# A change to a kernel

A Trainium2 kernel in raw Bass for eight cores. Each change is traced through the code before it is run; then its result is given, and at the end why.

## The inputs

From the reference program:

~~~python
D_MODEL = 1024
BATCH = 4
SEQ = 8192
DEPTH = 4
N_A = DEPTH // 2
N_B = DEPTH - N_A
EXPAND = 2
A_WIDTH = EXPAND * D_MODEL
POOL_WINDOWS = (2, 4, 8, 16)
N_POOL_GROUPS = len(POOL_WINDOWS)
GROUP_WIDTH = A_WIDTH // N_POOL_GROUPS
HEAD_DIM = 64
N_HEADS = D_MODEL // HEAD_DIM
N_KV_HEADS = max(1, N_HEADS // 8)
GQA_GROUPS = N_HEADS // N_KV_HEADS
B_WIDTH = N_HEADS * HEAD_DIM
WINDOW = 128
BLOCK = 128
N_BUCKETS = 32
MAX_DISTANCE = 128
EPS = 1e-6
NEG_INF = -1e30
def setup_inputs(seed: int = 0) -> dict:
    key = jax.random.key(seed)
    ks = jax.random.split(key, 18)
    D, E, GW = D_MODEL, A_WIDTH, GROUP_WIDTH
    nrm = jax.random.normal
    f32 = jnp.float32
    return {
        "x": nrm(ks[0], (BATCH, SEQ, D), f32),
        "c": nrm(ks[1], (BATCH, D), f32),
        "norm_g": 1.0 + 0.05 * nrm(ks[2], (DEPTH, D), f32),
        "ada_w": 0.5 * D ** -0.5 * nrm(ks[3], (DEPTH, D, 3 * D), f32),
        "ada_b": 0.02 * nrm(ks[4], (DEPTH, 3 * D), f32),
        "a_w_in": D ** -0.5 * nrm(ks[5], (N_A, D, 2 * E), f32),
        "a_w_group": GW ** -0.5 * nrm(ks[6], (N_A, N_POOL_GROUPS, GW, GW), f32),
        "a_scale": 1.0 + 0.1 * nrm(ks[7], (N_A, E), f32),
        "a_w_out": E ** -0.5 * nrm(ks[8], (N_A, E, D), f32),
        "kv_norm_g": 1.0 + 0.05 * nrm(ks[9], (D,), f32),
        "kv_ada_w": 0.5 * D ** -0.5 * nrm(ks[10], (D, 2 * D), f32),
        "kv_ada_b": 0.02 * nrm(ks[11], (2 * D,), f32),
        "w_kv": D ** -0.5 * nrm(ks[12], (D, 2 * N_KV_HEADS * HEAD_DIM), f32),
        "b_w_in": D ** -0.5 * nrm(ks[13], (N_B, D, 2 * B_WIDTH), f32),
        "b_sinks": 0.5 * nrm(ks[14], (N_B, N_HEADS), f32),
        "b_w_out": B_WIDTH ** -0.5 * nrm(ks[15], (N_B, B_WIDTH, D), f32),
        "rel_bias": 0.5 * nrm(ks[16], (N_BUCKETS, N_HEADS), f32),
        "final_g": 1.0 + 0.05 * nrm(ks[17], (D,), f32),
    }
~~~

## The kernel

This version passes the check below. Parts that the changes do not touch are left out, as marked.

~~~python
import contextlib
import math
import numpy as np
import concourse.bass as bass
import concourse.mybir as mybir
from concourse.bass_utils import run_bass_kernel_spmd
F32 = mybir.dt.float32
BF16 = mybir.dt.bfloat16
AF = mybir.ActivationFunctionType
ALU = mybir.AluOpType
D = 1024
SEQ = 8192
NB = 4
NCORES = 8
TOK = 4096
HALO = 160
NTOK = TOK + HALO
EPS = 1e-6
NEG = -30000.0
TA = 476
NA = 9
A_T0 = [t * TA for t in range(NA)]
A_T = [min(TA, NTOK - t * TA) for t in range(NA)]
GORD = (3, 2, 1, 0)
SLOT = {3: 0, 2: 1, 1: 2, 0: 3}
WO_K = tuple(g * 4 + j for g in GORD for j in range(4))
A_ST = [(l, t) for l in range(2) for t in range(NA)]
TB = 512
# ... lines 29 to 31 left out
JOBS = {}
# ... lines 33 to 38 left out
JOB_ORDER = [JOBS[(l, t, gi)] for l, t in A_ST for gi in range(4) if (l, t, gi) in JOBS]
AD_ORDER = [("ad", 0, hp) for hp in range(6)] + [j for j in JOB_ORDER if j[0] == "ad"]
# ... lines 41 to 54 left out
def build_nc():
# ... lines 56 to 59 left out
    cT = din("cT", [128, 8])
    vecs = din("vecs", [128, 80])
    adab = din("adab", [128, 112])
    ada = din("ada", [28, 128, 4096])
# ... lines 64 to 66 left out
    wo = din("wo", [2, 2, 128, 8192])
    wkv = din("wkv", [128, 2048])
    bq = din("bq", [2, 128, 8192])
    bz = din("bz", [2, 128, 8192])
    bo = din("bo", [2, 128, 8192])
    sinks = din("sinks", [128, 32])
    ebias = din("ebias", [2, 128, 2048])
    valid = din("valid", [128, 1])
    corr = din("corr", [128, 64])
    y = nc.dram_tensor("y", [128, 8, TOK], F32, kind="ExternalOutput").ap()
    xr = nc.dram_tensor("xr", [2, 128, 8, NTOK], F32, kind="Internal").ap()
    x3 = nc.dram_tensor("x3", [128, 8, TOK], F32, kind="Internal").ap()
    uscr = nc.dram_tensor("uscr", [4, 128, 4096], BF16, kind="Internal").ap()
    MM = {}
    BANK = {}
# ... lines 82 to 85 left out
    def group(key, banks):
        MM[key] = len(MM) + 1
        if banks is None:
            return
        if banks in RINGS:
            r = RINGS[banks]
            rr[banks] += 1
            banks = (r[(rr[banks] - 1) % len(r)],)
        BANK[key] = banks[0]
        BEFORE[key] = [holder[b] for b in banks if b in holder]
        for b in banks:
            holder[b] = key
    def job_groups(job, l):
        if job[0] == "f":
            for kc in range(4):
# ... lines 101 to 116 stand in the diff
                group(("z", l, t, g, j), "a")
            if gi == 1 and nx:
# ... lines 119 to 133 stand in the diff
        attn = i >= 0
        if attn:
            group(("s", i, 0, 0), (0, 1))
            group(("s", i, 0, 1), (2, 3))
        if i - 1 >= 8:
            group(("st", "F", i - 1), "p")
        for u in range(8):
            if attn and u < 7:
                group(("s", i, u + 1, 0), (0, 1))
            if 0 <= i + 1 < NI:
                group(("q", i + 1, u), "p")
# ... lines 145 to 176 left out
    RS_F = list(A_FR) + ["halo"]
# ... lines 178 to 183 left out
    RS = tally((f, n) for f in RS_F for n in range(2))
    H_F = [(f, "h") for f in A_FR] + [("halo", "kv")]
# ... lines 186 to 190 left out
    H = tally((f, c) for f in H_F for c in range(8))
# ... lines 192 to 199 left out
    GS = tally([j[1] for j in AD_ORDER if j[2] == 3])
# ... lines 201 to 208 left out
    A_IDX = {s: n for n, s in enumerate(A_ST)}
    with contextlib.ExitStack() as st_:
        def sem(name):
            return st_.enter_context(nc.semaphore(name))
        base = (nc.sbuf_base + 31) // 32 * 32
        assert base + 212800 <= nc.sbuf_usable_end
        def at(name, off, shape, dt):
            return nc.alloc_sbuf_tensor_at(name, [128] + list(shape), dt, offset=base + off)
        W = [at("W%d" % k, 16384 * k, [8192], BF16) for k in range(6)]
# ... lines 218 to 222 left out
        sS = [at("sA", 173344, [2, 16 + TA], F32), at("sB", 177280, [2, 16 + TA], F32)]
        sz = at("sz", 181536, [8, TA], BF16)
        rs = at("rs", 189728, [512], F32)
# ... lines 226 to 235 stand in the diff
        kd = at("kd", 156288, [33, 128], BF16)
        vx = at("vx", 164736, [33, 2, 65], BF16)
        hkv = at("hkv", 173344, [8, 512], BF16)
        pT = at("pT", 181536, [4, 1024], BF16)
        hx = at("hx", 181536, [8, 128], F32)
        kvw = at("kvw", 195872, [2048], BF16)
        E = at("E", 199968, [2, 2, 1024], BF16)
        cT_sb = at("cT_sb", 208160, [8], F32)
        cact = at("cact", 208192, [8], BF16)
        vecs_sb = at("vecs_sb", 208224, [80], F32)
        adab_sb = at("adab_sb", 208544, [112], F32)
        mods = at("mods", 208992, [112], F32)
        gs = at("gs", 209440, [40], F32)
        esink = at("esink", 209600, [2, 2, 2, 4], F32)
        valid_sb = at("valid_sb", 209728, [1], F32)
        corr_sb = at("corr_sb", 209760, [64], F32)
# ... lines 252 to 259 left out
        pb = st_.enter_context(nc.psum_tensor("pb", [128, 8, 512], F32))
        s_mm = sem("s_mm")
        s_acti = sem("s_acti")
        s_sq = sem("s_sq")
        s_rs = sem("s_rs")
        s_h = sem("s_h")
# ... lines 266 to 274 left out
        s_gs = sem("s_gs")
# ... lines 276 to 281 left out
        s_kv = sem("s_kv")
# ... lines 283 to 286 left out
        s_mb = sem("s_mb")
        s_rb = sem("s_rb")
        s_yf = sem("s_yf")
# ... lines 290 to 295 stand in the diff
        s_us = sem("s_us")
        s_kw = sem("s_kw")
        s_est = sem("s_est")
        s_xl = [sem("s_xl%d" % k) for k in range(2)]
        s_xst = [sem("s_xst%d" % k) for k in range(2)]
        s_bl = [sem("s_bl%d" % k) for k in range(3)]
        s_bst = [sem("s_bst%d" % k) for k in range(3)]
        s_hx = sem("s_hx")
        def emptied(key):
# ... lines 305 to 318 left out
            if k in ("k", "v"):
                return s_kv, KV[key]
# ... lines 321 to 325 left out
                return s_rb, CH[r]
            if k == "s":
                return s_ex, EX[r]
# ... lines 329 to 355 stand in the diff
            def take(key):
                for k in BEFORE[key]:
                    s_, n_ = emptied(k)
                    pe.wait_ge(s_, n_)
                return BANK[key]
            def ad(key, src):
                b = take(key)
                for n in range(4):
                    for k in range(8):
                        i_ = pe.matmul(pb[:, b, n:n + 1], lhsT=src[:, k * 512 + n * 128:k * 512 + (n + 1) * 128],
                                       rhs=cact[:, k:k + 1], start=(k == 0), stop=(k == 7))
                i_.then_inc(s_mm, 1)
            def fold(key, wu, wg, kk):
                b = take(key)
                for ic in range(4):
                    i_ = pe.matmul(pb[:, b, :], lhsT=wu[:, ic * 512 + kk * 128:ic * 512 + (kk + 1) * 128],
                                   rhs=wg[:, ic * 512:(ic + 1) * 512], start=(ic == 0), stop=(ic == 3))
                i_.then_inc(s_mm, 1)
            def stats_half(key, f, half, b, T):
                pe.wait_ge(s_sq, SQ[(f, half * 4 + 3)])
                for c in range(4):
# ... lines 377 to 402 stand in the diff
                        pe.wait_ge(s_up[g], 16)
                        pe.wait_ge(s_slot[SLOT[g]], SV[("z", 1, g)])
                    if gi == 0:
                        pe.wait_ge(s_h, H[((("A", l, t), "h"), 7)])
                    for j in range(4):
                        b = take(("u", l, t, g, j))
                        for k in range(8):
                            i_ = pe.matmul(pb[:, b, :T], lhsT=w[:, k * 512 + j * 128:k * 512 + (j + 1) * 128],
                                           rhs=h[:, k, :T], start=(k == 0), stop=(k == 7))
                        i_.then_inc(s_mm, 1)
                    for j in range(4):
                        b = take(("z", l, t, g, j))
                        for k in range(8):
                            i_ = pe.matmul(pb[:, b, :T],
                                           lhsT=w[:, 4096 + k * 512 + j * 128:4096 + k * 512 + (j + 1) * 128],
                                           rhs=h[:, k, :T], start=(k == 0), stop=(k == 7))
                        i_.then_inc(s_mm, 1)
                    if gi == 1 and nx:
                        take(("st",) + nx)
# ... lines 422 to 431 stand in the diff
                        if job[0] == "f":
                            for kc in range(4):
                                fold(("f", 1, job[1], job[2] * 4 + kc), aux[:, 0:2048], aux[:, 2048:4096], kc)
                        else:
                            ad(job, aux[:, 0:4096])
# ... lines 437 to 467 stand in the diff
            v_group(-1, 128)
            def norm_sum(key, f):
                b = take(key)
                for c in range(8):
                    if c % 4 == 0:
                        pe.wait_ge(s_sq, SQ[(f, c + 3)])
                    i_ = pe.matmul(pb[:, b, :], lhsT=ones[:], rhs=(xsq if c < 4 else xsq2)[:, c % 4, :],
                                   start=(c == 0), stop=(c == 7))
                i_.then_inc(s_mm, 1)
            def scores(i, u, kb):
                take(("s", i, u, kb))
                blk, hf = u // 2, u % 2
                key = 4 * (i % 8) + blk + kb
                for g in range(2):
                    i_ = pe.matmul(pb[:, 2 * kb + g, :].rearrange("p (a b) -> p a b", a=4),
# ... lines 483 to 485 left out
                i_.then_inc(s_mm, 1)
            def pv(i, u):
                take(("o", i, u))
                blk = u // 2
                pe.wait_ge(s_pt, EX[(i, u, 1)])
                for g in range(2):
                    for c in range(4):
                        for kb in range(2):
                            i_ = pe.matmul(pb[:, 4 + g, c * 128:c * 128 + 65],
# ... lines 495 to 497 left out
            def turn(i, u):
                b = take(("t", i, u))
                pe.wait_ge(s_o, UN[(i, u)])
                for c in range(4):
                    i_ = pe.transpose(out=pb[:, b, :].bitcast(BF16)[:, c * 128:(c + 1) * 128],
# ... lines 503 to 505 left out
            for i in ITEMS:
# ... lines 507 to 547 left out
                for c in range(8):
                    if 0 <= i + 1 < NI:
# ... lines 550 to 552 left out
                        for k in range(8):
                            i_ = pe.matmul(pb[:, b, :], lhsT=W[1][:, k * 1024 + c * 128:k * 1024 + (c + 1) * 128],
                                           rhs=h[:, k, :], start=(k == 0), stop=(k == 7))
                        i_.then_inc(s_mm, 1)
                    if c == 0 and attn:
                        turn(i, 7)
                if attn:
                    if i % 8 == 0:
                        pe.wait_ge(s_slot[2], SV[("o", layer_of(i))])
                    pe.wait_ge(s_mb, UN[(i, 7)])
                    for c in range(8):
                        b = take(("rb", i, c))
                        for k in range(8):
                            i_ = pe.matmul(pb[:, b, :], lhsT=W[2][:, k * 1024 + c * 128:k * 1024 + (c + 1) * 128],
                                           rhs=mb[:, k, :], start=(k == 0), stop=(k == 7))
                        i_.then_inc(s_mm, 1)
# ... lines 569 to 578 stand in the diff
            def norm(f, key, b, T):
                act.wait_ge(s_mm, MM[key])
                act.activation(out=rs[:, :T], in_=pb[:, b, :T], func=AF.Ln, bias=epsb[:], scale=1.0 / D).then_inc(s_rs, 1)
                act.wait_ge(s_rs, RS[(f, 0)])
                act.activation(out=rs[:, :T], in_=rs[:, :T], func=AF.Exp, scale=-0.5).then_inc(s_rs, 1)
            def shifted(f, c, dst, l, T):
                act.wait_ge(s_tmp, H[(f, c)])
                act.activation(out=dst[:, c, :T], in_=tmp[:, c % 2, :T], func=AF.Identity,
                               bias=mods[:, shift_col(l) + c:shift_col(l) + c + 1]).then_inc(s_h, 1)
            def fold_out(key, dst, kk):
                act.wait_ge(s_mm, MM[key])
                act.activation(out=dst[:, kk * 512:(kk + 1) * 512], in_=pb[:, BANK[key], :],
                               func=AF.Copy).then_inc(s_fo, 1)
            act.wait_ge(s_xl[0], 16)
            squares(("A", 0, 0), 0, xA[0], A_T[0])
            act.wait_ge(s_mm, MM[("sta", 0, 0)])
# ... lines 595 to 600 stand in the diff
            nfold = 0
            for l, t in A_ST:
                T = A_T[t]
                nx = next_stage(l, t)
                n = A_IDX[(l, t)]
# ... lines 606 to 613 stand in the diff
                        act.wait_ge(s_m, M[(l, t, g + 2, 1)])
                    elif n:
                        act.wait_ge(s_m, M[A_ST[n - 1] + (g - 2, 1)])
                    for j in range(4):
                        kk = g * 4 + j
                        act.wait_ge(s_mm, MM[("u", l, t, g, j)])
                        src = pb[:, BANK[("u", l, t, g, j)], :]
                        col = V_AS + l * 16 + kk
                        if t == 0:
                            act.activation(out=v[:, sl + j, 16:16 + HALO], in_=src[:, 0:HALO], func=AF.Identity,
                                           scale=vsc[:, l * 16 + kk:l * 16 + kk + 1])
                            act.activation(out=v[:, sl + j, 16 + HALO:16 + T], in_=src[:, HALO:T], func=AF.Identity,
                                           scale=vecs_sb[:, col:col + 1]).then_inc(s_u, 1)
                        else:
                            act.activation(out=v[:, sl + j, 16:16 + T], in_=src[:, :T], func=AF.Identity,
                                           scale=vecs_sb[:, col:col + 1]).then_inc(s_u, 1)
                    if gi in (1, 2) and nx:
                        if gi == 1:
                            act.wait_ge(s_xl[(n + 1) % 2], 16 * ((n + 1) // 2 + 1))
                        else:
                            act.wait_ge(s_mm, MM[("sta",) + nx])
# ... lines 635 to 641 left out
                    if JOBS.get((l, t, gi), ("",))[0] == "f":
                        _, fg, kh = JOBS[(l, t, gi)]
# ... lines 644 to 646 left out
                        for kc in range(4):
                            fold_out(("f", 1, fg, kh * 4 + kc), aux[:, 4096:6144], kc)
                if nx:
                    if nx[1] == 0:
# ... lines 651 to 660 stand in the diff
            squares("halo", 1, hx, 128)
            norm("halo", ("st", "halo"), 7, 128)
# ... lines 663 to 668 stand in the diff
                    if SQ_F[j] != "halo":
                        act.wait_ge(s_mm, MM[("st",) + (SQ_F[j] if SQ_F[j][0] == "F" else SQ_F[j][1:])])
                act.activation(out=(xsq if c < 4 else xsq2)[:, c % 4, :], in_=xB[i % 3][:, c, :],
                               func=AF.Square).then_inc(s_sq, 1)
            def expo(i, u, kb):
                act.wait_ge(s_mm, MM[("s", i, u, kb)])
                if EX[(i, u, kb)] > 2:
# ... lines 676 to 682 stand in the diff
                    expo(i, 0, 0)
                    expo(i, 0, 1)
                if i - 1 >= 8:
                    if i + 1 < NI:
                        act.wait_ge(s_tmp, H[((("B", i + 1), "h"), 7)])
                    norm(("F", i - 1), ("st", "F", i - 1), BANK[("st", "F", i - 1)], TB)
                for u in range(8):
# ... lines 690 to 696 left out
                    if u in (5, 6) and i + 2 < NI:
                        if u == 5:
                            act.wait_ge(s_bl[(i + 2) % 3], 16 * ((i + 2) // 3 + 1))
                        for c in range((u - 5) * 4, (u - 4) * 4):
                            squares_b(("B", i + 2), c, i + 2)
                if i + 2 < NI:
                    if i - 1 >= 8:
                        act.wait_ge(s_yf, YF[(i - 1, 7)])
                    elif i >= -1:
                        act.wait_ge(s_tmp, H[((("B", i + 1), "h"), 7)])
# ... lines 707 to 712 stand in the diff
                        act.activation(out=szb[:, c, :], in_=pb[:, BANK[("zb", i + 1, c)], :],
                                       func=AF.Silu).then_inc(s_zb, 1)
                    if i + 2 < 8:
# ... lines 716 to 719 left out
                        shifted((("B", i + 2), "kv"), c, hkv, 4, TB)
                if i + 2 < NI:
                    if i + 2 == 0:
                        act.wait_ge(s_ad, AD[("ad", 3, 5)])
# ... lines 724 to 727 left out
                        act.wait_ge(s_rb, CH[(i, c)])
                        squares_b(("F", i), c, i)
            act.wait_ge(s_yf, YF[(NI - 2, 7)])
# ... lines 731 to 737 stand in the diff
                              op0=ALU.mult).then_inc(s_dvi, 1)
            def ad_out(key):
                _, L, hp = key
                c0 = mod_col(L, hp)
                dve.wait_ge(s_mm, MM[key])
                dve.tensor_tensor(out=mods[:, c0:c0 + 4], in0=pb[:, BANK[key], 0:4], in1=adab_sb[:, c0:c0 + 4],
                                  op=ALU.add).then_inc(s_ad, 1)
                if hp == 3:
                    dve.wait_ge(s_ad, AD[key])
                    ng = V_NG + L * 8 if L < 4 else V_KVG
                    sc = L * 24 + 8
                    dve.scalar_tensor_tensor(out=gs[:, L * 8:(L + 1) * 8], in0=mods[:, sc:sc + 8], scalar=1.0,
                                             in1=vecs_sb[:, ng:ng + 8], op0=ALU.add, op1=ALU.mult).then_inc(s_gs, 1)
            tmps = [0]
            def scaled(f, c, x, L, T):
                if tmps[0] >= 2:
                    dve.wait_ge(s_h, tmps[0] - 1)
                tmps[0] += 1
                dve.scalar_tensor_tensor(out=tmp[:, c % 2, :T], in0=x[:, c, :T], scalar=gs[:, L * 8 + c:L * 8 + c + 1],
                                         in1=rs[:, :T], op0=ALU.mult, op1=ALU.mult).then_inc(s_tmp, 1)
            for hp in range(4):
                ad_out(("ad", 0, hp))
            dve.wait_ge(s_gs, GS[0])
# ... lines 761 to 766 stand in the diff
                n = A_IDX[(l, t)]
                x = xA[n % 2]
# ... lines 769 to 774 stand in the diff
                    if t == 0:
                        dve.memset(v[:, sl:sl + 4, 0:16], 0.0).then_inc(s_hal, 1)
                    else:
                        dve.tensor_copy(out=v[:, sl:sl + 4, 0:16], in_=uh[:, g * 4:g * 4 + 4, :]).then_inc(s_hal, 1)
                    for jp in range(2):
# ... lines 780 to 787 left out
                        src = vv
                        lo = 0
                        for k in range(g + 1):
# ... lines 791 to 793 left out
                            dst = sS[k % 2]
                            dve.tensor_tensor(out=dst[:, :, lo + d:16 + T], in0=src[:, :, lo + d:16 + T],
                                              in1=src[:, :, lo:16 + T - d], op=ALU.add).then_inc(s_sum, 1)
                            src = dst
                            lo += d
                        dve.wait_ge(s_sum, SUM[(l, t, g, jp, g)])
                        if t == 0:
                            cols = src[:, :, 16 + HALO:32 + HALO]
                            dve.tensor_tensor(out=cols, in0=cols,
                                              in1=corr_sb[:, g * 16:(g + 1) * 16].unsqueeze(1).to_broadcast([128, 2, 16]),
# ... lines 804 to 806 left out
                        dve.scalar_tensor_tensor(out=yb[:, :, 16:16 + T], in0=src[:, :, 16:16 + T], scalar=1.0 / w,
                                                 in1=vv[:, :, 16:16 + T], op0=ALU.mult, op1=ALU.subtract).then_inc(s_y, 1)
                        dve.wait_ge(s_z, Z[(l, t, g, 2 * jp + 1)])
                        if n and gi == 0 and jp == 0:
                            dve.wait_ge(s_mm, MM[("res",) + A_ST[n - 1] + (7,)])
# ... lines 812 to 820 stand in the diff
                    gc = gate_col(l) + c
                    dve.wait_ge(s_mm, MM[("res", l, t, c)])
                    dve.scalar_tensor_tensor(out=x[:, c, :T], in0=pb[:, BANK[("res", l, t, c)], :T],
                                             scalar=mods[:, gc:gc + 1], in1=x[:, c, :T],
                                             op0=ALU.mult, op1=ALU.add).then_inc(s_res, 1)
                if nx:
# ... lines 827 to 856 stand in the diff
            dve.wait_ge(s_kv, KV[("v", -1)])
            dve.tensor_scalar(out=vx[:, 0, :, :].rearrange("p a b -> p (a b)"),
                              in0=vx[:, 0, :, :].rearrange("p a b -> p (a b)"),
                              scalar1=valid_sb[:, 0:1], scalar2=None, op0=ALU.mult).then_inc(s_vm, 1)
# ... lines 861 to 880 left out
            def gate(i, u):
                blk, hf = u // 2, u % 2
# ... lines 883 to 892 left out
            for i in ITEMS:
# ... lines 894 to 928 left out
                def residual(c):
                    gc = gate_col(layer_of(i)) + c
                    dve.wait_ge(s_mm, MM[("rb", i, c)])
                    dve.scalar_tensor_tensor(out=xB[i % 3][:, c, :], in0=pb[:, BANK[("rb", i, c)], :],
                                             scalar=mods[:, gc:gc + 1], in1=xB[i % 3][:, c, :],
                                             op0=ALU.mult, op1=ALU.add).then_inc(s_rb, 1)
# ... lines 935 to 941 left out
            dve.wait_ge(s_rs, RS[(("F", NI - 1), 1)])
# ... lines 943 to 946 left out
        def _(pool):
            pool.memset(ident[:], 0.0).then_inc(s_pooli, 1)
            pool.wait_ge(s_pooli, 1)
            pool.affine_select(out=ident[:], in_=ident[:], pattern=[[-1, 128]], compare_op=ALU.not_equal, fill=1.0,
# ... lines 951 to 987 stand in the diff
                if job[0] == "f":
                    _, g, kh = job
                    pool.dma_start(out=aux[:, 0:2048], in_=wuT[1, g][:, kh * 2048:(kh + 1) * 2048]).then_inc(s_aux, 16)
                    pool.dma_start(out=aux[:, 2048:4096], in_=wgr[1, g]).then_inc(s_aux, 16)
                else:
                    _, L, hp = job
                    pool.dma_start(out=aux[:, 0:4096], in_=ada[L * 6 + hp]).then_inc(s_aux, 16)
            for n in range(14):
                job_in(n)
            for g in GORD:
# ... lines 998 to 1014 stand in the diff
            pool.dma_start(out=W[1][:], in_=bz[1]).then_inc(s_slot[1], 16)
            pool.wait_ge(s_mm, MM[("rb", 7, 7)])
# ... lines 1017 to 1025 stand in the diff
                src = xT if l == 0 else xr[0]
                if l == 1:
                    k = A_IDX[(0, t)]
                    sp.wait_ge(s_xst[k % 2], 32 * (k // 2 + 1))
                if n >= 2:
                    sp.wait_ge(s_xst[n % 2], 32 * (n // 2))
                    sp.wait_ge(s_xl[n % 2], 16 * (n // 2))
                sp.dma_start(out=xA[n % 2][:, :, :T], in_=src[:, :, A_T0[t]:A_T0[t] + T]).then_inc(s_xl[n % 2], 16)
            def x_out(n):
                l, t = A_ST[n]
                T = A_T[t]
                for half in range(2):
                    sp.wait_ge(s_res, RES[(l, t, half * 4 + 3)])
# ... lines 1039 to 1044 stand in the diff
                for gi, g in enumerate(GORD):
                    if JOBS.get((l, t, gi), ("",))[0] == "f":
                        _, fg, kh = JOBS[(l, t, gi)]
                        nfold += 1
                        sp.wait_ge(s_fo, FO[("f", 1, fg, kh * 4 + 3)])
                        sp.dma_start(out=uscr[fg][:, kh * 2048:(kh + 1) * 2048], in_=aux[:, 4096:6144]).then_inc(s_us, 16)
                    if (l, t) == (0, NA - 1):
                        if gi == 0:
                            sp.wait_ge(s_us, 16 * 8)
                        sp.wait_ge(s_mm, MM[("u", 0, t, g, 3)])
                        sp.dma_start(out=W[SLOT[g]][:, 0:4096], in_=uscr[g]).then_inc(s_up[g], 16)
                if (l, t) == (1, NA - 1):
                    sp.wait_ge(s_xst[0], 32 * 9)
                    sp.dma_start(out=est[:], in_=ebias[0]).then_inc(s_est, 16)
                    sp.wait_ge(s_mm, MM[("z", 1, t, 0, 3)])
                    sp.wait_ge(s_xst[1], 32 * 8)
                    sp.dma_start(out=xB[0][:], in_=xr[1][:, :, HALO:HALO + TB]).then_inc(s_bl[0], 16)
# ... lines 1062 to 1068 left out
            def b_in(i):
                t0 = (i % 8) * TB
# ... lines 1071 to 1132 left out
    vecs = np.concatenate([fm(norm_g[l]) for l in range(4)] + [fm(kv_norm_g), fm(final_g)]
                          + [fm(a_scale[l]) for l in range(2)], axis=1)
    adab = np.concatenate([fm(ada_b[l]) for l in range(4)] + [fm(kv_ada_b)], axis=1)
    sk = f32(b_sinks).reshape(2, 2, 2, 4).transpose(0, 2, 1, 3)
    sinks = np.ascontiguousarray(np.broadcast_to(sk.reshape(1, 32), (128, 32)))
    ada = [pkn(ada_w[l][:, p * 512:(p + 1) * 512], 8) for l in range(4) for p in range(6)]
# ... lines 1139 to 1142 left out
    wo = np.empty((2, 2, 128, 8192), np.float32)
# ... lines 1144 to 1149 left out
        for half in range(2):
# ... lines 1151 to 1162 left out
        b, half = core // 2, core % 2
# ... lines 1164 to 1169 left out
        corr = np.ones((4, 16), np.float32)
# ... lines 1171 to 1188 left out
    res = run_bass_kernel_spmd(nc, in_maps, core_ids=list(range(NCORES)))
    out = np.empty((NB, SEQ, D), np.float32)
    for core in range(NCORES):
        b, half = core // 2, core % 2
# ... lines 1193 to 1195 left out
~~~

## The check

Each version is built for the chip and then run in the instruction-level simulator with its race detector on. The run must end, and the outputs must be finite and agree with the reference within bounds. A version can fail by a data race, a semaphore race, a deadlock, NaN or inf, wrong values, a read of memory that it has not written, or a refusal by the build. The simulator fills memory that was never written with NaN and refuses most reads of bytes that still belong to an earlier tile.

## Change 1, to the kernel above

~~~diff
--- before.py
+++ after.py
@@ -101,16 +101,21 @@
                 group(("f", 1, job[1], job[2] * 4 + kc), "a")
         else:
             group(job, "a")
+    group(("sta", 0, 0), None)
+    group(("st", 0, 0), (7,))
+    for kc in range(8):
+        group(("f", 0, GORD[0], kc), "a")
     for hp in range(4):
         group(("ad", 0, hp), "a")
-    group(("sta", 0, 0), None)
-    group(("st", 0, 0), (7,))
     for l, t in A_ST:
         nx = next_stage(l, t)
         for gi, g in enumerate(GORD):
-            if (l, t) == (0, 0):
+            if (l, t) == (0, 0) and gi:
                 for kc in range(8):
                     group(("f", 0, g, kc), "a")
+            if (l, t) == (0, 0) and gi == 2:
+                group(("ad", 0, 4), "a")
+                group(("ad", 0, 5), "a")
             for j in range(4):
                 group(("u", l, t, g, j), "a")
             for j in range(4):
@@ -119,15 +124,13 @@
                 group(("sta",) + nx, None)
             if gi == 2 and nx:
                 group(("st",) + nx, (7,))
-            if (l, t) == (0, 0) and gi == 1:
-                group(("ad", 0, 4), "a")
-                group(("ad", 0, 5), "a")
             if (l, t, gi) in JOBS:
                 job_groups(JOBS[(l, t, gi)], l)
         for c in range(8):
+            if (l, t) == (1, NA - 1) and c == 4:
+                group(("sta", "halo"), None)
+                group(("st", "halo"), (7,))
             group(("res", l, t, c), "a")
-    group(("sta", "halo"), None)
-    group(("st", "halo"), (7,))
     group(("k", -1), "p")
     group(("v", -1), "p")
     for i in ITEMS:
@@ -226,10 +229,10 @@
         tmp = at("tmp", 191776, [2, 512], F32)
         aux = at("aux", 195872, [6144], BF16)
         xB = [at("xB%d" % k, 16384 * (3 + k), [8, 512], F32) for k in range(3)]
-        q = at("q", 98304, [2, 8, 512], BF16)
-        szb = at("szb", 114688, [8, 512], BF16)
-        xsq2 = at("xsq2", 122880, [4, 512], BF16)
-        est = at("est", 98304, [2048], F32)
+        q = at("q", 102400, [2, 8, 512], BF16)
+        szb = at("szb", 118784, [8, 512], BF16)
+        xsq2 = at("xsq2", 98304, [4, 512], BF16)
+        est = at("est", 102400, [2048], F32)
         mb = at("mb", 141056, [8, 512], BF16)
         pe_ = at("pe", 149248, [2, 1024], BF16)
         otm = at("otm", 153344, [2, 512], BF16)
@@ -290,6 +293,7 @@
         s_pooli = sem("s_pooli")
         s_vo = sem("s_vo")
         s_init = sem("s_init")
+        s_ct = sem("s_ct")
         s_slot = [sem("s_slot%d" % k) for k in range(6)]
         s_up = [sem("s_up%d" % g) for g in range(4)]
         s_aux = sem("s_aux")
@@ -329,27 +333,26 @@
             if k == "o":
                 return s_o, UN[r]
             return s_mb, UN[r]
-        SV = {}
+        B0 = {0: 0, 1: 0, 2: 32, 3: 64}
+        SV = {"shift": 32, "gate": 64, "scale": 32}
         for g in GORD:
-            b0 = 32 if g == 0 else 0
-            SV[("z", 0, g)] = b0 + 16
-            SV[("z", 1, g)] = b0 + 32
-        SV["scale"] = 32
-        SV[("wo", 0, 0)], SV[("wo", 1, 0)] = 64 + 16, 64 + 32
-        SV["shift"], SV["gate"] = 32, 64
-        SV[("wo", 0, 1)], SV[("wo", 1, 1)] = 64 + 16, 64 + 32
+            for l in range(2):
+                SV[("z", l, g)] = B0[SLOT[g]] + 16 * (l + 1)
+        for l in range(2):
+            for half in range(2):
+                SV[("wo", l, half)] = 32 + 16 * (l + 1)
         for L in (2, 3):
             for n, k in enumerate(("q", "z", "o")):
-                SV[(k, L)] = 32 + 16 * (L - 1)
-        AUXV = {("first", 3): 32, ("first", 1): 64}
+                SV[(k, L)] = B0[n] + 32 + 16 * (L - 1)
+        AUXV = {("first", 3): 32, ("first", 0): 64}
         n_ = 64
         for j in JOB_ORDER:
             n_ += 32 if j[0] == "f" else 16
             AUXV[j] = n_
         def fold_src(g):
-            if g in (3, 1):
+            if g in (3, 0):
                 return aux, s_aux, AUXV[("first", g)]
-            return W[4], s_slot[4], 32 if g == 2 else 64
+            return (W[4], s_slot[4], 32) if g == 2 else (W[5], s_slot[5], 32)
         block = st_.enter_context(nc.Block())
         @block.tensor
         def _(pe):
@@ -377,26 +380,47 @@
                     i_ = pe.matmul(pb[:, b, :T], lhsT=ones[:], rhs=xsq[:, c, :T],
                                    start=(half == 0 and c == 0), stop=(half == 1 and c == 3))
                 i_.then_inc(s_mm, 1)
+            def k_group(i, T):
+                b = take(("k", i))
+                for k in range(8):
+                    i_ = pe.matmul(pb[:, b, :T], lhsT=kvw[:, k * 128:(k + 1) * 128], rhs=hkv[:, k, :T],
+                                   start=(k == 0), stop=(k == 7))
+                i_.then_inc(s_mm, 1)
+            def v_group(i, T):
+                b = take(("v", i))
+                for blk in range(T // 128):
+                    for k in range(8):
+                        i_ = pe.matmul(pb[:, b, blk * 128:(blk + 1) * 128], lhsT=hkv[:, k, blk * 128:(blk + 1) * 128],
+                                       rhs=kvw[:, 1024 + k * 128:1024 + (k + 1) * 128], start=(k == 0), stop=(k == 7))
+                i_.then_inc(s_mm, 1)
+            def fold_group(g):
+                src, s_, n_ = fold_src(g)
+                pe.wait_ge(s_, n_)
+                for kc in range(8):
+                    fold(("f", 0, g, kc), src[:, (kc // 4) * 2048:(kc // 4 + 1) * 2048], src[:, 4096:6144], kc % 4)
+            pe.wait_ge(s_pooli, 3)
+            stats_half(None, ("A", 0, 0), 0, 7, A_T[0])
+            stats_half(None, ("A", 0, 0), 1, 7, A_T[0])
+            fold_group(GORD[0])
             pe.wait_ge(s_acti, 1)
             for hp in range(4):
                 if hp == 0:
-                    pe.wait_ge(s_slot[5], SV["shift"])
+                    pe.wait_ge(s_slot[3], SV["shift"])
                 if hp == 2:
-                    pe.wait_ge(s_slot[3], SV["scale"])
-                ad(("ad", 0, hp), W[5 if hp < 2 else 3][:, (hp % 2) * 4096:(hp % 2 + 1) * 4096])
-            pe.wait_ge(s_pooli, 3)
-            stats_half(None, ("A", 0, 0), 0, 7, A_T[0])
-            stats_half(None, ("A", 0, 0), 1, 7, A_T[0])
+                    pe.wait_ge(s_slot[2], SV["scale"])
+                ad(("ad", 0, hp), W[3 if hp < 2 else 2][:, (hp % 2) * 4096:(hp % 2 + 1) * 4096])
             for l, t in A_ST:
                 T = A_T[t]
                 nx = next_stage(l, t)
                 for gi, g in enumerate(GORD):
                     w = W[SLOT[g]]
                     if (l, t) == (0, 0):
-                        src, s_, n_ = fold_src(g)
-                        pe.wait_ge(s_, n_)
-                        for kc in range(8):
-                            fold(("f", 0, g, kc), src[:, (kc // 4) * 2048:(kc // 4 + 1) * 2048], src[:, 4096:6144], kc % 4)
+                        if gi:
+                            fold_group(g)
+                        if gi == 2:
+                            pe.wait_ge(s_slot[3], SV["gate"])
+                            for hp in (4, 5):
+                                ad(("ad", 0, hp), W[3][:, (hp % 2) * 4096:(hp % 2 + 1) * 4096])
                         pe.wait_ge(s_fo, FO[("f", 0, g, 7)])
                         pe.wait_ge(s_slot[SLOT[g]], SV[("z", 0, g)])
                     if (l, t) == (1, 0):
@@ -422,10 +446,6 @@
                         stats_half(None, ("A",) + nx, 0, 7, A_T[nx[1]])
                     if gi == 2 and nx:
                         stats_half(None, ("A",) + nx, 1, 7, A_T[nx[1]])
-                    if (l, t) == (0, 0) and gi == 1:
-                        pe.wait_ge(s_slot[5], SV["gate"])
-                        for hp in (4, 5):
-                            ad(("ad", 0, hp), W[5][:, (hp % 2) * 4096:(hp % 2 + 1) * 4096])
                     if (l, t, gi) in JOBS:
                         job = JOBS[(l, t, gi)]
                         pe.wait_ge(s_aux, AUXV[job])
@@ -437,31 +457,27 @@
                 if t == 0:
                     pe.wait_ge(s_slot[4], SV[("wo", l, 0)])
                     pe.wait_ge(s_slot[5], SV[("wo", l, 1)])
-                for c in range(8):
-                    b = take(("res", l, t, c))
-                    for n, kk in enumerate(WO_K):
+                def out(c, lo, hi):
+                    b = take(("res", l, t, c)) if lo == 0 else BANK[("res", l, t, c)]
+                    for n in range(lo, hi):
+                        kk = WO_K[n]
                         if c == 0 and n % 2 == 0:
                             pe.wait_ge(s_m, M[(l, t, kk // 4, (kk % 4) // 2)])
                         w = W[4 + kk // 8]
                         i_ = pe.matmul(pb[:, b, :T], lhsT=w[:, (kk % 8) * 1024 + c * 128:(kk % 8) * 1024 + (c + 1) * 128],
                                        rhs=m[:, kk, :T], start=(n == 0), stop=(n == 15))
-                    i_.then_inc(s_mm, 1)
-            def k_group(i, T):
-                b = take(("k", i))
-                for k in range(8):
-                    i_ = pe.matmul(pb[:, b, :T], lhsT=kvw[:, k * 128:(k + 1) * 128], rhs=hkv[:, k, :T],
-                                   start=(k == 0), stop=(k == 7))
-                i_.then_inc(s_mm, 1)
-            def v_group(i, T):
-                b = take(("v", i))
-                for blk in range(T // 128):
-                    for k in range(8):
-                        i_ = pe.matmul(pb[:, b, blk * 128:(blk + 1) * 128], lhsT=hkv[:, k, blk * 128:(blk + 1) * 128],
-                                       rhs=kvw[:, 1024 + k * 128:1024 + (k + 1) * 128], start=(k == 0), stop=(k == 7))
-                i_.then_inc(s_mm, 1)
-            take(("st", "halo"))
-            stats_half(None, "halo", 0, 7, 128)
-            stats_half(None, "halo", 1, 7, 128)
+                        if n == 15:
+                            i_.then_inc(s_mm, 1)
+                out(0, 0, 12)
+                out(1, 0, 12)
+                out(0, 12, 16)
+                out(1, 12, 16)
+                for c in range(2, 8):
+                    if (l, t) == (1, NA - 1) and c == 4:
+                        take(("st", "halo"))
+                        stats_half(None, "halo", 0, 7, 128)
+                        stats_half(None, "halo", 1, 7, 128)
+                    out(c, 0, 16)
             pe.wait_ge(s_kw, 16)
             pe.wait_ge(s_h, H[(("halo", "kv"), 7)])
             k_group(-1, 128)
@@ -569,10 +585,8 @@
             norm_sum(("st", "F", NI - 1), ("F", NI - 1))
         @block.scalar
         def _(act):
-            act.wait_ge(s_init, 16 * 6)
+            act.wait_ge(s_ct, 16)
             act.activation(out=cact[:], in_=cT_sb[:], func=AF.Silu).then_inc(s_acti, 1)
-            es = esink[:].rearrange("p a b c d -> p (a b c d)")
-            act.activation(out=es, in_=es, func=AF.Exp).then_inc(s_acti, 1)
             def squares(f, half, x, T):
                 for c in range(half * 4, half * 4 + 4):
                     act.activation(out=xsq[:, c % 4, :T], in_=x[:, c, :T], func=AF.Square).then_inc(s_sq, 1)
@@ -595,6 +609,11 @@
             squares(("A", 0, 0), 1, xA[0], A_T[0])
             act.wait_ge(s_pooli, 4)
             norm(("A", 0, 0), ("st", 0, 0), 7, A_T[0])
+            act.wait_ge(s_init, 16 * 5)
+            es = esink[:].rearrange("p a b c d -> p (a b c d)")
+            act.activation(out=es, in_=es, func=AF.Exp).then_inc(s_acti, 1)
+            for kc in range(8):
+                fold_out(("f", 0, GORD[0], kc), W[SLOT[GORD[0]]], kc)
             act.wait_ge(s_ad, AD[("ad", 0, 1)])
             for c in range(8):
                 shifted((("A", 0, 0), "h"), c, h, 0, A_T[0])
@@ -606,8 +625,9 @@
                 for gi, g in enumerate(GORD):
                     sl = (g % 2) * 4
                     if (l, t) == (0, 0):
-                        for kc in range(8):
-                            fold_out(("f", 0, g, kc), W[SLOT[g]], kc)
+                        if gi:
+                            for kc in range(8):
+                                fold_out(("f", 0, g, kc), W[SLOT[g]], kc)
                         if gi == 0:
                             act.wait_ge(s_dvi, 2)
                     if gi >= 2:
@@ -651,10 +671,11 @@
                         act.wait_ge(s_ad, AD[("ad", 1, 5)])
                     for c in range(8):
                         shifted((("A",) + nx, "h"), c, h, nx[0], A_T[nx[1]])
-            for hb in range(2):
+            def table(hb):
                 act.wait_ge(s_est, 16 * (hb + 1))
-                act.wait_ge(s_mm, MM[JOB_ORDER[-1]])
                 act.activation(out=E[:, hb, :, :].rearrange("p a b -> p (a b)"), in_=est[:], func=AF.Exp).then_inc(s_eb, 1)
+            act.wait_ge(s_mm, MM[JOB_ORDER[-1]])
+            table(0)
             act.wait_ge(s_hx, 16)
             squares("halo", 0, hx, 128)
             act.wait_ge(s_mm, MM[("sta", "halo")])
@@ -663,6 +684,7 @@
             act.wait_ge(s_ad, AD[("ad", 4, 3)])
             for c in range(8):
                 shifted(("halo", "kv"), c, hkv, 4, 128)
+            table(1)
             def squares_b(f, c, i):
                 if c == 0:
                     j = SQ_F.index(f) - 1
@@ -676,7 +698,6 @@
                     act.wait_ge(s_pt, EX[(i, u, kb)] - 2)
                 act.activation(out=pe_[:, kb, :], in_=pb[:, 2 * kb:2 * kb + 2, :].rearrange("p a b -> p (a b)"),
                                func=AF.Exp, scale=0.125).then_inc(s_ex, 1)
-            act.wait_ge(s_xst[1], 32 * 9)
             for i in ITEMS:
                 attn = i >= 0
                 if attn:
@@ -707,6 +728,8 @@
                     norm(("B", i + 2), ("st", i + 2), BANK[("st", i + 2)], TB)
                 if attn and i + 1 < NI:
                     act.wait_ge(s_mb, UN[(i, 7)])
+                if i == -1:
+                    act.wait_ge(s_xst[1], 32 * 9)
                 for c in range(8):
                     if 0 <= i + 1 < NI:
                         act.wait_ge(s_mm, MM[("zb", i + 1, c)])
@@ -731,7 +754,7 @@
             norm(("F", NI - 1), ("st", "F", NI - 1), BANK[("st", "F", NI - 1)], TB)
         @block.vector
         def _(dve):
-            dve.wait_ge(s_init, 16 * 6)
+            dve.wait_ge(s_init, 16 * 5)
             dve.wait_ge(s_pooli, 2)
             dve.tensor_copy(out=identb[:], in_=ident[:]).then_inc(s_dvi, 1)
             dve.tensor_scalar(out=vsc[:], in0=vecs_sb[:, V_AS:V_AS + 32], scalar1=valid_sb[:, 0:1], scalar2=None,
@@ -761,6 +784,19 @@
             dve.wait_ge(s_rs, RS[(("A", 0, 0), 1)])
             for c in range(8):
                 scaled((("A", 0, 0), "h"), c, xA[0], 0, A_T[0])
+            def kv_out(i, T):
+                t0 = 0 if i < 0 else 4 * i + 1
+                nb = T // 128
+                dve.wait_ge(s_mm, MM[("k", i)])
+                dve.tensor_copy(out=kd[:, t0:t0 + nb, :],
+                                in_=pb[:, BANK[("k", i)], :T].rearrange("p (a b) -> p a b", a=nb)).then_inc(s_kv, 1)
+            def v_out(i, T):
+                t0 = 0 if i < 0 else 4 * i + 1
+                nb = T // 128
+                dve.wait_ge(s_mm, MM[("v", i)])
+                dve.tensor_copy(out=vx[:, t0:t0 + nb, :, 0:64],
+                                in_=pb[:, BANK[("v", i)], :T].rearrange("p (a g d) -> p a g d", a=nb, g=2)
+                                ).then_inc(s_kv, 1)
             for l, t in A_ST:
                 T = A_T[t]
                 nx = next_stage(l, t)
@@ -769,6 +805,9 @@
                 for gi, g in enumerate(GORD):
                     sl = (g % 2) * 4
                     w = 2 ** (g + 1)
+                    if (l, t) == (0, 0) and gi == 2:
+                        ad_out(("ad", 0, 4))
+                        ad_out(("ad", 0, 5))
                     first = M[(l, t, g, 0)]
                     if first > 1:
                         dve.wait_ge(s_m, first - 1)
@@ -812,9 +851,6 @@
                         dve.wait_ge(s_y, Y[(l, t, g, jp)])
                         dve.tensor_tensor(out=m[:, g * 4 + 2 * jp:g * 4 + 2 * jp + 2, :T], in0=yb[:, :, 16:16 + T],
                                           in1=sz[:, sl + 2 * jp:sl + 2 * jp + 2, :T], op=ALU.mult).then_inc(s_m, 1)
-                    if (l, t) == (0, 0) and gi == 1:
-                        ad_out(("ad", 0, 4))
-                        ad_out(("ad", 0, 5))
                     if JOBS.get((l, t, gi), ("",))[0] == "ad":
                         ad_out(JOBS[(l, t, gi)])
                 def residual(c):
@@ -827,30 +863,23 @@
                     dve.wait_ge(s_rs, RS[(("A",) + nx, 1)])
                     if nx[1] == 0:
                         dve.wait_ge(s_gs, GS[nx[0]])
-                for c in range(8):
+                for c in range(8 if nx else 0):
                     if nx:
                         scaled((("A",) + nx, "h"), c, xA[(n + 1) % 2], nx[0], A_T[nx[1]])
                     if c >= 2:
                         residual(c - 2)
-                residual(6)
-                residual(7)
-            def kv_out(i, T):
-                t0 = 0 if i < 0 else 4 * i + 1
-                nb = T // 128
-                dve.wait_ge(s_mm, MM[("k", i)])
-                dve.tensor_copy(out=kd[:, t0:t0 + nb, :],
-                                in_=pb[:, BANK[("k", i)], :T].rearrange("p (a b) -> p a b", a=nb)).then_inc(s_kv, 1)
-            def v_out(i, T):
-                t0 = 0 if i < 0 else 4 * i + 1
-                nb = T // 128
-                dve.wait_ge(s_mm, MM[("v", i)])
-                dve.tensor_copy(out=vx[:, t0:t0 + nb, :, 0:64],
-                                in_=pb[:, BANK[("v", i)], :T].rearrange("p (a g d) -> p a g d", a=nb, g=2)
-                                ).then_inc(s_kv, 1)
-            dve.wait_ge(s_rs, RS[("halo", 1)])
-            dve.wait_ge(s_gs, GS[4])
-            for c in range(8):
-                scaled(("halo", "kv"), c, hx, 4, 128)
+                if nx:
+                    residual(6)
+                    residual(7)
+                else:
+                    for c in range(4):
+                        residual(c)
+                    dve.wait_ge(s_rs, RS[("halo", 1)])
+                    dve.wait_ge(s_gs, GS[4])
+                    for c in range(8):
+                        scaled(("halo", "kv"), c, hx, 4, 128)
+                    for c in range(4, 8):
+                        residual(c)
             kv_out(-1, 128)
             dve.wait_ge(s_vo, 1)
             v_out(-1, 128)
@@ -951,37 +980,39 @@
                                base=0, channel_multiplier=1).then_inc(s_pooli, 1)
             pool.memset(ones[:], 1.0).then_inc(s_pooli, 1)
             pool.memset(epsb[:], EPS).then_inc(s_pooli, 1)
-            for hp in range(2):
-                pool.dma_start(out=W[5][:, hp * 4096:(hp + 1) * 4096], in_=ada[hp]).then_inc(s_slot[5], 16)
-            for hp in range(2):
-                pool.dma_start(out=W[3][:, hp * 4096:(hp + 1) * 4096], in_=ada[2 + hp]).then_inc(s_slot[3], 16)
             def fold_in(g):
                 dst, s_, n_ = fold_src(g)
                 pool.dma_start(out=dst[:, 0:4096], in_=wuT[0, g]).then_inc(s_, 16)
                 pool.dma_start(out=dst[:, 4096:6144], in_=wgr[0, g]).then_inc(s_, 16)
             def z_in(l, g):
                 pool.dma_start(out=W[SLOT[g]][:, 4096:8192], in_=wz[l, g]).then_inc(s_slot[SLOT[g]], 16)
+            def ada_in(slot, hp0):
+                for hp in range(2):
+                    pool.dma_start(out=W[slot][:, hp * 4096:(hp + 1) * 4096], in_=ada[hp0 + hp]).then_inc(s_slot[slot], 16)
+            pool.wait_ge(s_xl[0], 16)
             fold_in(3)
+            ada_in(3, 0)
+            ada_in(2, 2)
             z_in(0, 3)
             fold_in(2)
             z_in(0, 2)
+            fold_in(1)
             pool.wait_ge(s_mm, MM[("ad", 0, 1)])
-            for hp in range(2):
-                pool.dma_start(out=W[5][:, hp * 4096:(hp + 1) * 4096], in_=ada[4 + hp]).then_inc(s_slot[5], 16)
+            ada_in(3, 4)
+            pool.wait_ge(s_mm, MM[("ad", 0, 3)])
+            z_in(0, 1)
             pool.wait_ge(s_mm, MM[("f", 0, 3, 7)])
-            fold_in(1)
-            z_in(0, 1)
+            fold_in(0)
+            pool.wait_ge(s_mm, MM[("f", 0, 1, 7)])
+            pool.dma_start(out=W[5][:], in_=wo[0, 1]).then_inc(s_slot[5], 16)
+            pool.wait_ge(s_mm, MM[("ad", 0, 5)])
+            z_in(0, 0)
             pool.wait_ge(s_mm, MM[("f", 0, 2, 7)])
-            fold_in(0)
-            z_in(0, 0)
-            pool.wait_ge(s_mm, MM[("ad", 0, 5)])
-            pool.dma_start(out=W[5][:], in_=wo[0, 1]).then_inc(s_slot[5], 16)
-            pool.wait_ge(s_mm, MM[("f", 0, 0, 7)])
             pool.dma_start(out=W[4][:], in_=wo[0, 0]).then_inc(s_slot[4], 16)
             def job_in(n):
                 job = JOB_ORDER[n]
                 if n == 0:
-                    pool.wait_ge(s_mm, MM[("f", 0, 1, 7)])
+                    pool.wait_ge(s_mm, MM[("f", 0, 0, 7)])
                 else:
                     pj = JOB_ORDER[n - 1]
                     pool.wait_ge(s_mm, MM[("f", 1, pj[1], pj[2] * 4 + 3)] if pj[0] == "f" else MM[pj])
@@ -998,17 +1029,24 @@
                 pool.wait_ge(s_mm, MM[("z", 0, NA - 1, g, 3)])
                 z_in(1, g)
             pool.wait_ge(s_mm, MM[("res", 0, NA - 1, 7)])
+            pool.wait_ge(s_xl[0], 16 * (A_IDX[(1, 1)] // 2 + 1))
             pool.dma_start(out=W[5][:], in_=wo[1, 1]).then_inc(s_slot[5], 16)
             pool.dma_start(out=W[4][:], in_=wo[1, 0]).then_inc(s_slot[4], 16)
             for n in range(14, len(JOB_ORDER)):
                 job_in(n)
-            for k, g, src in ((0, 3, bq), (1, 2, bz), (2, 1, bo)):
-                pool.wait_ge(s_mm, MM[("z", 1, NA - 1, g, 3)])
-                pool.dma_start(out=W[k][:], in_=src[0]).then_inc(s_slot[k], 16)
+            pool.wait_ge(s_mm, MM[("z", 1, NA - 1, 3, 3)])
+            pool.dma_start(out=W[0][:], in_=bq[0]).then_inc(s_slot[0], 16)
             pool.wait_ge(s_mm, MM[JOB_ORDER[-1]])
             pool.dma_start(out=kvw[:], in_=wkv).then_inc(s_kw, 16)
             pool.wait_ge(s_m, M[(1, NA - 1, 0, 1)])
             pool.memset(vx[:].rearrange("p a b c -> p (a b c)"), 1.0).then_inc(s_vo, 1)
+            pool.wait_ge(s_mm, MM[("z", 1, NA - 1, 1, 3)])
+            pool.wait_ge(s_hx, 16)
+            pool.wait_ge(s_bl[0], 16)
+            pool.dma_start(out=W[1][:], in_=bz[0]).then_inc(s_slot[1], 16)
+            for k in (1, 2):
+                pool.wait_ge(s_bl[k], 16)
+            pool.dma_start(out=W[2][:], in_=bo[0]).then_inc(s_slot[2], 16)
             pool.wait_ge(s_mm, MM[("q", 7, 7)])
             pool.dma_start(out=W[0][:], in_=bq[1]).then_inc(s_slot[0], 16)
             pool.wait_ge(s_mm, MM[("zb", 7, 7)])
@@ -1017,9 +1055,6 @@
             pool.dma_start(out=W[2][:], in_=bo[1]).then_inc(s_slot[2], 16)
         @block.sync
         def _(sp):
-            for dst, src in ((cT_sb, cT), (vecs_sb, vecs), (adab_sb, adab), (valid_sb, valid), (corr_sb, corr)):
-                sp.dma_start(out=dst[:], in_=src).then_inc(s_init, 16)
-            sp.dma_start(out=esink[:].rearrange("p a b c d -> p (a b c d)"), in_=sinks).then_inc(s_init, 16)
             def x_in(n):
                 l, t = A_ST[n]
                 T = A_T[t]
@@ -1039,6 +1074,11 @@
                     sp.dma_start(out=xr[l][:, half * 4:half * 4 + 4, A_T0[t]:A_T0[t] + T],
                                  in_=xA[n % 2][:, half * 4:half * 4 + 4, :T]).then_inc(s_xst[n % 2], 16)
             x_in(0)
+            sp.dma_start(out=cT_sb[:], in_=cT).then_inc(s_ct, 16)
+            for dst, src in ((vecs_sb, vecs), (adab_sb, adab), (valid_sb, valid), (corr_sb, corr)):
+                sp.dma_start(out=dst[:], in_=src).then_inc(s_init, 16)
+            sp.dma_start(out=esink[:].rearrange("p a b c d -> p (a b c d)"), in_=sinks).then_inc(s_init, 16)
+            sp.wait_ge(s_slot[2], SV["scale"])
             x_in(1)
             nfold = 0
             for n, (l, t) in enumerate(A_ST):
~~~

### Trace

1. Hunks in order.
 - `group` order: stats(0,0) and the eight folds of g=3 precede ad 0-3; ad 4,5 move to gi 2; halo stats (bank 7) sit before res c=4 of (1,8).
 - Addresses: q 102400, szb 118784, xsq2 98304, est 102400.
 - New `s_ct`; SV, AUXV and `fold_src` renumbered.
 - PE: k_group and v_group moved up, `fold_group`, new start, `out` split in two parts, halo stats moved.
 - ACT: start order, `table(hb)`, `s_xst[1]` wait moved to i == -1.
 - DVE: `s_init` 80, ad 4,5 moved, last-stage residuals interleaved with the halo.
 - Pool: load order, new waits on `s_xl`, `s_hx`, `s_bl`.
 - SP: x_in(0) first, small loads after, wait on `s_slot[2]`.

2. Does PE increment `s_mm` in `group` order? Start: sta, st, f(0,3,0..7), ad 0..3; PE runs the two stats halves, `fold_group(GORD[0])`, four ads. Stage (0,0): gi 1 has f then u; gi 2 has f, ad 4, ad 5, u; PE does the same. Last stage: res 0..3, sta halo, st halo, res 4..7; PE calls both halves at `c == 4` before `out(4, 0, 16)`. `out` increments only at `n == 15`, so res 0 precedes res 1. The counts agree.

3. Is the split accumulation legal? out(0,0,12) and out(1,0,12) are open together in two successive banks of ring "a". The Trainium skill's PSUM page makes two open groups dangerous only in one bank and quadrant; these banks differ. `take` runs at lo == 0 and BANK is reused later. Waits for m sit on c == 0: n=0..10 before out(1,0,12), n=12 and 14 in out(0,12,16) before out(1,12,16). Every m quarter is covered.

4. Slot counts. `SLOT` is 3:0, 2:1, 1:2, 0:3.
 - Slot 0: z(0,3)=16, z(1,3)=32, bq 48 and 64; SV q = 0+32+16 = 48, then 64.
 - Slot 1 gives the same.
 - Slot 2: ada 2,3 = 32, z(0,1)=48, z(1,1)=64, bo 80; SV o = 32+32+16 = 80.
 - Slot 3: ada 0,1 = 32, ada 4,5 = 64, z(0,0)=80, z(1,0)=96; SV = 64+16 and 64+32.
 - Slots 4, 5: fold source 32, wo 48, then 64; SV = 48, 64.
 - aux: fold 3 = 32, fold 0 = 64, and jobs count on from 64.
All match.

5. Are weight bytes overwritten while in use? W[3] takes ada 4,5 after `MM[("ad", 0, 1)]`; W[2]'s z half waits for ad 3; ACT's fold_out into W[2][0:4096] follows f(0,1), which PE issues after ad 3. fold_out into W[3] follows f(0,0), after ad 5 in gi 2, and z_in(0,0) waits for ad 5. W[5] takes wo after f(0,1,7), W[4] after f(0,2,7), aux takes fold 0 after f(0,3,7). Ordered throughout.

6. Can the start lock? Pool waits `s_xl[0]` 16, met by SP's first DMA. SP then waits `s_slot[2]` 32, met by ada_in(2,2), which follows only ungated loads. PE's eight folds need ACT to empty banks; ACT does the squares, norm and esink before fold_out, and PE has already issued the stats. ACT waits for ad 1 only after all eight fold_outs. Pool then waits ad 1, ad 3, f(0,3,7), f(0,1,7), ad 5, f(0,2,7). PE's gi 2 needs W[5] fold, slot 2 at 48 and slot 3 at 64, all issued before pool waits f(0,1,7). gi 3 needs aux 64 (issued) and slot 3 at 80 (after ad 5). DVE's ad_out 4,5 before the gi 2 arithmetic blocks nothing PE needs first: ACT's wait `M[(l, t, g + 2, 1)]` concerns gi 0, finished earlier. No cycle.

7. Are constants loaded before use? `s_ct` gates cact. `s_init` now has five DMAs, 80; DVE waits 80 before vsc and ACT before esink. epsb is covered by `s_pooli` 4, vsc by `s_dvi` 2 at gi 0.

8. First job: `job_in(0)` waits f(0,0,7), which PE issues in gi 3. A job at (0,0,2) or earlier would lock; JOBS is left out. The old wait on f(0,1,7) already excluded gi 0 and 1, so only gi 2 is in question. The unseen lines decide it.

9. Pool's `s_xl[0]` target: A_IDX[(1,1)]=10, 16*(5+1)=96, the load n=10. Even loads 0,2,..,10 make six. SP reaches it through stage 8's store, which needs nothing from pool's wo(1) loads. It closes.

10. Moved addresses. est waits `s_xst[0]` 288, so xA[0] evidently starts near 98304; 8*476*4=15232 gives an end of 113536 if unpadded (its line is left out). xsq2 is 98304..102400, est 102400..110592, q[0] 102400..110592, q[1] 110592..118784, szb 118784..126976. xsq2, est and q[0] lie in xA[0]; q[1] and szb reach xA[1]. Is xsq2 written before xA[0] is stored? ACT has passed table(0), whose `s_est` 16 follows SP's wait for 288. Is szb written before xA[1] is stored? `if i == -1: act.wait_ge(s_xst[1], 32 * 9)` stands before the first szb write, item 0. q[1], item 1, needs h of B1, which ACT writes after that wait. q[0] over est: PE's q(0) needs h of B0, written by ACT after table(1). The est reload ends at 110592 and misses xsq2. All ordered.

11. Tail cycle? DVE: residual 0..3, then waits `RS[("halo", 1)]`, then residual 4..7. ACT's halo needs table(0) and `s_hx`. SP's x_out(17) waits for residual 7; were the hx load issued after x_out(17), SP, ACT and DVE would lock. Those lines (1062 to 1068) are left out; est and xB[0] stand ahead in the same block and their waits (z, earlier stores) do not involve stage 17's residuals, which suits an early hx. Not decided by print. PE res 4..7 do not wait on the halo's DVE work beyond emptied banks. rs is reused after shifted(1,8) saw DVE's tmp; bank 7 through `take`. hkv overlaps sS, whose last sums precede `scaled` on DVE.

12. Pool's new tail waits: `s_hx`, `s_bl[0]`, then bz; `s_bl[1]`, `s_bl[2]`, then bo. xB[1] and xB[2] lie in W[4], W[5], free after res(1,8,7); no such load need wait for bo, though the lines are unseen. W[1], W[2] are free after z(1,8,1,3), which follows z(1,8,2,3). Item 0's zb needs only bz.

13. Weighing: no printed line yields a fault. What remains is unseen placement: the hx load against x_out(17), and a possible job at (0,0,2). The riskiest new access is szb and q[1] over xA[1], closed by the `s_xst[1]` wait at i == -1. The forecast is a pass, with a deadlock as the main alternative.

Verdict before the run: it passes the check (chance of passing: 80 in 100).

### Result

The version passed the check. It also gave the right result on a Trainium2 chip.

## Why change 1 passed

A near version deadlocked:

~~~text
DeadlockException: Deadlock detected!
simulate(): machine quiescent with 5 timeline(s) still parked — deadlock:
  Core 0: DVE waits for PE, PE waits for DVE.
  Core 0: DVE is stuck at I-24435 (EventSemaphore, just before kernel.py:861): s_mm (Sem100) is 849 and must be >= 851. PE I-9381 (Matmult, kernel.py:394) would add 1, but comes 8 instructions after I-9373, where PE is stuck; 938 more instructions would add to it.
  Core 0: PE is stuck at I-9373 (EventSemaphore, just before kernel.py:394): s_kv (Sem121) is 0 and must be >= 1. DVE I-24440 (TensorCopy, kernel.py:793) would add 1, but comes 5 instructions after I-24435, where DVE is stuck; 17 more instructions would add to it.
[cut]
~~~

From that version to this one:

~~~diff
--- before.py
+++ after.py
@@ -131,8 +131,7 @@
                 group(("sta", "halo"), None)
                 group(("st", "halo"), (7,))
-            if (l, t) == (1, NA - 1) and c == 6:
-                group(("k", -1), (7,))
-                group(("v", -1), (7,))
             group(("res", l, t, c), "a")
+    group(("k", -1), "p")
+    group(("v", -1), "p")
     for i in ITEMS:
         attn = i >= 0
@@ -479,10 +478,9 @@
                         stats_half(None, "halo", 0, 7, 128)
                         stats_half(None, "halo", 1, 7, 128)
-                    if (l, t) == (1, NA - 1) and c == 6:
-                        pe.wait_ge(s_kw, 16)
-                        pe.wait_ge(s_h, H[(("halo", "kv"), 7)])
-                        k_group(-1, 128)
-                        v_group(-1, 128)
                     out(c, 0, 16)
+            pe.wait_ge(s_kw, 16)
+            pe.wait_ge(s_h, H[(("halo", "kv"), 7)])
+            k_group(-1, 128)
+            v_group(-1, 128)
             def norm_sum(key, f):
                 b = take(key)
~~~

The easiest place to break is the tail of the last stage, where DVE works in a fixed order: residuals 0 to 3, the halo's `scaled`, residuals 4 to 7, then `kv_out(-1, 128)`. PE must therefore finish every `res` group before it waits for anything that `kv_out` gives.

This version does so. `k_group(-1, 128)` and `v_group(-1, 128)` stand after the loop that ends with `out(c, 0, 16)`, and their `group` calls follow the loop's too. Whatever banks ring `"p"` holds (its line is left out), a wait of V for K is met: K's matmuls are issued, and every residual that DVE does before `kv_out` has its `res` group issued.

The near version put both groups at `c == 6`, both in bank 7. `take(("v", -1))` then waits for K's bank to be emptied: `s_kv` at least 1. The counts fit: 849 is K, 850 would be V, 851 is `res` 6. DVE is stuck in `residual(6)` needing 851. I-24440, the K copy, comes five instructions later, behind residuals 6 and 7 and its own wait. PE's I-9381 is the last of V's eight matmuls after the wait at I-9373. The rule comes from the code (`take` with `emptied`) and the message, which names the pair.

The trace in hindsight. The forecast was right. Steps 2 and 11 carried the tail, but neither tested K and V against `kv_out`, the place where the near version locks.

Step 6, "concerns gi 0": at gi 3, `g + 2` is 2, which is gi 1; both groups precede the `ad_out` calls, so its conclusion holds.

Step 8, "so only gi 2 is in question", is false. The old Pool stream already waited for `MM[("f", 0, 0, 7)]` before loading W[4], ahead of `job_in(0)`, so a job at gi 2 was already excluded.

Step 3's different banks and step 10's place of xA rested on left-out lines. The result settles step 11's doubt: the hx load does not stand behind `x_out(17)`.

To carry over. When a matmul group is moved in among others, check that the engine emptying its bank does not first need a later group of the same PE stream that PE issues only after it has waited for that emptying, above all when two moved groups share one bank.
